# A change to a kernel

A Trainium2 kernel in raw Bass. Each change is traced through the code before it is run; then its result is given, and at the end why.

## The inputs

From the reference program:

~~~python
D_MODEL = 1024
BATCH = 1
SEQ = 256
DEPTH = 2
CHUNK = 64
Q_BLOCK = 128
N_MIXERS = 2
N_RET_LAYERS = (DEPTH + 1) // 2
N_DIFF_LAYERS = DEPTH // 2
MIX_WIDTH = D_MODEL
MEM_LEN = 256
MEM_HEADS = 4
MEM_HEAD_DIM = 64
MEM_WIDTH = MEM_HEADS * MEM_HEAD_DIM
MAIN_WIDTH = MIX_WIDTH - MEM_WIDTH
RET_HEADS = 6
RET_V_DIM = MAIN_WIDTH // RET_HEADS
RET_QK_DIM = RET_V_DIM // 2
DIFF_HEADS = 6
DIFF_HEAD_DIM = MAIN_WIDTH // (2 * DIFF_HEADS)
DIFF_V_DIM = 2 * DIFF_HEAD_DIM
IN_WIDTH = 3 * MAIN_WIDTH + MEM_WIDTH
FFN_DIM = -(-8 * D_MODEL // (3 * 256)) * 256
EPS = 1e-6
DEPTH_2 = 1
HEAD_DIM = 64
SSD_HEADS = 16
SSD_GROUPS = 2
SSD_STATE = 128
SSD_CONV = 4
SSD_CHUNK = 128
SSD_WIDTH = SSD_HEADS * HEAD_DIM
SSD_BC_WIDTH = SSD_GROUPS * SSD_STATE
SSD_XBC_WIDTH = SSD_WIDTH + 2 * SSD_BC_WIDTH
FOX_HEADS = 16
FOX_WIDTH = FOX_HEADS * HEAD_DIM
MIX_WIDTH_2 = SSD_WIDTH + FOX_WIDTH
D_FF = 2816
FFN_CONV = 3
NORM_EPS = 1e-6
Z_END = SSD_WIDTH
XBC_END = Z_END + SSD_XBC_WIDTH
def setup_inputs(seed=0):
    out = dict(first_inputs(seed))
    for name, value in second_inputs(seed + 1).items():
        if name != "x":
            out[name + "_2"] = value
    return out
def setup_inputs(seed=0):
    import zlib
    import numpy as np
    out = dict(_drawn_inputs(seed))
    spreads = {}
    factors = {'mem_norm_w': 8.0,
     'mem_q_norm_w': 8.0,
     'mem_k_norm_w': 8.0,
     'ret_gn_w': 3.983,
     'diff_q_norm_w': 5.045,
     'diff_k_norm_w': 5.384,
     'diff_lambda_q2': 8.0,
     'diff_subln_w': 5.259,
     'norm_mix_w_2': 4.131,
     'ssd_conv_b_2': 14.709,
     'ssd_norm_w_2': 24.561,
     'fox_q_norm_w_2': 22.566,
     'fox_k_norm_w_2': 8.0,
     'norm_ffn_w_2': 5.796,
     'ffn_conv_b_2': 6.099,
     'ssd_d_2': 64.0}
    for name, (base, spread) in spreads.items():
        noise = np.random.default_rng([zlib.crc32(name.encode()), seed]).standard_normal(out[name].shape)
        drawn = base * np.exp(spread * noise) if base else spread * noise
        out[name] = jnp.asarray(drawn.astype(out[name].dtype))
    for name, factor in factors.items():
        out[name] = (out[name] * factor).astype(out[name].dtype)
    return out
~~~

## The kernel

This version passes the check below. Parts that the changes do not touch are left out, as marked.

~~~python
import math
from contextlib import ExitStack
import numpy as np
import concourse.bass as bass
from concourse import mybir
P = 128
T = 256
DM = 1024
KT = DM // P
FF = 2816
FT = FF // P
RING = 4
AHEAD = 3
EPS = 1e-6
MASKED = 1e30
LAMBDA_INIT = 0.8 - 0.6 * math.exp(-0.3)
RET_HEADS = DIFF_HEADS = 6
SSD_HEADS = 16
# ... lines 19 to 27 stand in the diff
         "in2": list(range(8, 20)) + [SMALL] + list(range(8))
         + [t for j in range(4) for t in (20 + 2 * j, 21 + 2 * j, 28 + 2 * j, 29 + 2 * j, 36 + 2 * j, 37 + 2 * j)]}
PARAMS = [("attn0", 8), ("attn1", 8), ("mem", 8), ("ffn0", 8), ("ffn1", 8), ("mix2", 8), ("ffn2", 8),
# ... lines 31 to 34 left out
for _n, _w in PARAMS:
    PCOL[_n] = _at
# ... lines 37 to 43 stand in the diff
    _at += _w
NCONST = _at
def constants():
    c = np.zeros((P, NCONST), np.float32)
    def put(name, a):
        c[:, CCOL[name]:CCOL[name] + a.shape[1]] = a
    put("ident", np.eye(P))
    put("ones1024", np.full((P, P), 1 / 1024))
    put("ones512", np.full((P, P), 1 / 512))
    put("ones128", np.full((P, P), 1 / 128))
# ... lines 54 to 64 stand in the diff
        self.name, self.n, self.blocks, self.ring0, self.out0 = name, n, blocks, ring0, out0
        self.per = len(blocks)
# ... lines 67 to 69 left out
    def tile(self, i, c):
        g = self.ring0 + c
        return g % RING, g + self.body * i
    def out(self, i, c):
        return self.out0 + c // self.per + (self.body // self.per) * i
def phases():
    at, out, all_, widths = 0, 0, {}, []
    for name, n, blocks, body in PHASES:
        p = all_[name] = Phase(name, n, blocks, body, at, out)
        at, out = at + n, out + p.outs
        widths += [b * P for b in blocks] * p.outs
    return all_, widths
def plans():
    plan = {0: [[] for _ in range(28)], 1: [[] for _ in range(28)], 2: [[] for _ in range(61)]}
    def at(layer, slot, kind, *key):
        plan[layer][slot].append((kind, *key))
    def norm(layer, slot, tile, soon=False):
        at(layer, slot, "squares", tile)
        at(layer, slot + 1, "norm", tile)
# ... lines 89 to 91 left out
            plan[layer][slot + 3].insert(0, ("norm_out", tile))
    def unit(layer, slot, kind, h, maps=1):
        at(layer, slot + 2, "values", kind, h)
        for m in range(maps):
            at(layer, slot + 1, "softmax", kind, h, m)
        at(layer, slot + 1, "weights", kind, h)
        for m in range(maps):
            at(layer, slot, "scores", kind, h, m)
# ... lines 100 to 108 left out
    for n, slot in enumerate((5, 6, 9, 10, 13, 14)):
        at(0, slot, "turn", 6 + n)
    for h, slot in enumerate((9, 10, 11, 12, 14, 15)):
# ... lines 112 to 118 left out
    for half_, slot in ((0, 19), (1, 19), (2, 20)):
        at(0, slot, "gate_silu", half_)
    for half_, slot in ((0, 19), (1, 19), (2, 20)):
# ... lines 122 to 129 left out
    for n, slot in enumerate((7, 8, 13, 14, 19, 20)):
        at(1, slot, "turn", 12 + n)
    for h, slot in enumerate((9, 10, 14, 15, 22, 23)):
# ... lines 133 to 146 left out
    for k in (4, 5):
        at(1, 27, "mix", k)
# ... lines 149 to 175 stand in the diff
            at(2, slot + 2, "mix", 4 * g + k)
    return plan
def program(nc, x_in, mem_in, params_in, consts_in, w, out):
    f32, f32r = mybir.dt.float32, mybir.dt.float32r
    ALU, ACT = mybir.AluOpType, mybir.ActivationFunctionType
    AX = mybir.AxisListType.X
    PH, WIDTH = phases()
    PLAN = plans()
    NRING = len(WIDTH)
    MUL, ADD, SUB = ALU.mult, ALU.add, ALU.subtract
    ds = bass.ds
    with ExitStack() as ctx:
        def sb(name, cols, dt=f32):
            return ctx.enter_context(nc.sbuf_tensor(name, [P, cols], dt))
        def sem(name):
            return ctx.enter_context(nc.semaphore(name))
# ... lines 192 to 200 left out
        v_tok = sb("v_tok", 2 * DM)
        x_tok = sb("x_tok", 2 * DM)
        par = sb("par", NPARAM)
        con = sb("con", NCONST)
        scratch = sb("scratch", 4 * T)
# ... lines 206 to 212 stand in the diff
        halo = sb("halo", 2 * 264)
        negmax, rowsum, rrow = sb("negmax", 4), sb("rowsum", 4), sb("rrow", 4)
        lam = sb("lam", 8)
        tmp = sb("tmp", 3072)
        roots_b = sb("roots_b", 512)
# ... lines 218 to 231 stand in the diff
        gate_s, gate, val, prod = (tmp[:, a:a + 512] for a in (0, 512, 1024, 1536))
        conv_out, tap_c, tap_a, tap_b = (tmp[:, a:a + 512] for a in (512, 1024, 2048, 2560))
        w_loaded = [sem(f"w_loaded{s}") for s in range(RING)]
        hi_done = sem("hi_done")
        lo_done = sem("lo_done")
        tile_done = sem("tile_done")
        out_ready = sem("out_ready")
        par_loaded, con_loaded = sem("par_loaded"), sem("con_loaded")
# ... lines 240 to 243 left out
        newton, rstd_done = sem("newton"), sem("rstd_done")
# ... lines 245 to 249 left out
        np_sq, np_ms, np_ln, np_rt, np_nt, np_out = (sem(f"norm_{s}") for s in ("sq", "ms", "ln", "rt", "nt", "out"))
        weighted = sem("weighted")
        tr_ps, tr_out = sem("tr_ps"), sem("tr_out")
        r_dec, r_s, r_pt, r_o, r_out = (sem(f"ret_{s}") for s in ("dec", "s", "pt", "o", "out"))
        r_gate, r_gated = sem("ret_gate"), sem("ret_gated")
        sm_s, sm_b, sm_m, sm_e = (sem(f"soft_{s}") for s in ("s", "b", "m", "e"))
        sm_r, sm_n, sm_t, sm_pt, sm_o, sm_out = (sem(f"soft_{s}") for s in ("r", "n", "t", "pt", "o", "out"))
        mix_hi, mix_lo = sem("mix_hi"), sem("mix_lo")
        lam_in, lam_ps, lam_e, lam_done = sem("lam_in"), sem("lam_ps"), sem("lam_e"), sem("lam_done")
# ... lines 259 to 265 stand in the diff
        block = ctx.enter_context(nc.Block())
        def tile(buf, k, width=T):
            return buf[:, ds(k * T, width)]
        def two(buf, h):
            return buf[:, h * T:(h + 1) * T]
        def pcol(name, k=0, rows=P):
            return par[0:rows, ds(k + PCOL[name], 1)]
        def cmat(name, width=P):
# ... lines 274 to 279 stand in the diff
                 ("attn1", "in1", xw_hi, xw_lo), ("ffn1", "up1", xw_hi, xw_lo), ("mix2", "in2", xw_hi, xw_lo),
                 ("ffn2", "up2", xw_hi, xw_lo)]
        LAST_Q = {0: 1, 1: 3, 2: 5}
        OUT = 1 / (1 - LAMBDA_INIT) ** 2
        SPEC = {(0, 20): ("ones64", 1.0, 0, "memk0", 0), (0, 24): ("ones64", 1.0, 0, "memk1", 0),
# ... lines 285 to 293 left out
        TURN = {(0, 22): (x_tok, 0), (0, 23): (x_tok, P), (0, 26): (x_tok, 2 * P), (0, 27): (x_tok, 3 * P)}
# ... lines 295 to 300 left out
        SLOPE = [2.0 ** (-8.0 * (h + 1) / DIFF_HEADS) for h in range(DIFF_HEADS)]
# ... lines 302 to 308 stand in the diff
            so_far[name] = so_far.get(name, 0) + 1
        for layer in range(3):
# ... lines 311 to 320 left out
        def norm_of(layer, t):
            for a in (t, t - 1):
                if ("norm", ("norm", layer, a)) in number:
                    return norm_no(layer, a)
            return None
        def arrived(eng, layer, t):
# ... lines 327 to 335 left out
            else:
                order = ORDER[f"in{layer}"]
                last = order.index(t)
                eng.wait_ge(out_ready, PH[f"in{layer}"].out0 + last + 1)
        def mixed_tile(eng, layer, k):
# ... lines 341 to 346 left out
            if layer == 2 and k < 8:
                eng.wait_ge(np_out, number["norm", ("group_norm", 2, k // 4)] + 1)
            elif layer == 0 and k < 6:
# ... lines 350 to 355 stand in the diff
        unit_head, unit_ends = {}, {}
        for (name_, key_), n_ in number.items():
# ... lines 358 to 401 left out
        def _(pe):
# ... lines 403 to 444 left out
            def mixed_ready(layer):
# ... lines 446 to 452 stand in the diff
            def bank5_free():
                if issued["turn"]:
# ... lines 455 to 466 stand in the diff
                pe.wait_ge(gs_sum, 4 * g + 4)
                bank4_free()
                mm(bank[4][:, 0:T], cmat("ones512"), gsum, start=True, stop=True).then_inc(np_ms, 1)
                issued["norm"] += 1
            def turn(layer, t):
                arrived(pe, layer, t)
                bank5_free()
                for tt in range(2):
                    last = nc.tensor.transpose(bank[5][:, tt * P:(tt + 1) * P],
# ... lines 476 to 481 left out
            def values_causal(o, v0, v1, p, done):
                mm(o[:, 0:T], v0, p[:, 0:T], start=True, stop=False)
                mm(o[:, P:T], v1, p[:, T:T + P], start=False, stop=True).then_inc(done, 1)
# ... lines 485 to 493 left out
            def ret_out(layer, h):
                pe.wait_ge(r_pt, h + 1)
                pe.wait_ge(tr_out, number["turn", (0, 6 + h)] + 1)
# ... lines 497 to 500 left out
            def scores(layer, kind, h, m):
                n = number["scores", (layer, kind, h, m)]
# ... lines 503 to 536 stand in the diff
                last.then_inc(sm_t, 1)
            def values(layer, kind, h):
                hd = number["weights", (layer, kind, h)]
                t, full = filled(layer, kind, h)
                f = number["fill", (layer, t)]
# ... lines 542 to 557 stand in the diff
                mm(o[:, 0:T], tok(x_tok, c0, 64, 1), p[:, T:2 * T], start=False, stop=True).then_inc(sm_o, 1)
            def c_times_b(layer, _):
                bank4_free()
                bank5_free()
                for g in range(2):
# ... lines 563 to 592 stand in the diff
                        if kind in DO:
# ... lines 594 to 610 left out
        def _(act):
# ... lines 612 to 740 left out
            def ret_out(layer, h):
                act.wait_ge(r_o, h + 1)
                A(tile(u, 37 + h), bank[6][:, 0:T], ACT.Copy).then_inc(r_out, 1)
            def gate_silu(layer, n):
                arrived(act, 0, 13 + 2 * n)
                a = (12 + 2 * n) * T
                A(u[:, a:a + 2 * T], u[:, a:a + 2 * T], ACT.Silu).then_inc(r_gate, 1)
                if n == 2:
                    ln_and_exp()
# ... lines 750 to 756 stand in the diff
                for it, (a, width) in enumerate([(0, T), (T, T)] if kind == "mem" else [(0, P), (P, T)]):
                    c = 2 * (n % 2) + it
                    last = A(p[:, a:a + width], src[:, a:a + width], ACT.Exp, bias=negmax[:, c:c + 1],
                             accum_out=rowsum[:, c:c + 1])
                last.then_inc(sm_e, 1)
            def weights(layer, kind, h):
                hd = number["weights", (layer, kind, h)]
                act.wait_ge(sm_t, hd + 1)
# ... lines 765 to 771 stand in the diff
            def c_times_b(layer, _):
                act.wait_ge(cb_ps, 2)
# ... lines 774 to 793 stand in the diff
                ln_and_exp()
            def ssd_square(layer, t):
                act.wait_ge(ss_g, t + 1)
                if t:
                    act.wait_ge(gs_sum, t)
                if t == 4:
                    act.wait_ge(np_ms, number["norm", ("group_norm", 2, 0)] + 1)
# ... lines 801 to 808 stand in the diff
                        before(c)
# ... lines 810 to 823 left out
            def kv_after(ph, i, c):
                if i == 0:
                    act.wait_ge(x_loaded, 16)
# ... lines 827 to 832 stand in the diff
                    act.wait_ge(lam_ps, 1)
                    A(lam[:, 2:4], bank[5][:, 0:2], ACT.Exp, scale=1024.0).then_inc(lam_e, 1)
# ... lines 835 to 907 left out
        def _(dve):
            V = nc.vector
# ... lines 910 to 1015 left out
            def in_evac(layer):
                def evac(ph, i, c, ps):
                    t = ORDER[ph.name][c]
# ... lines 1019 to 1027 stand in the diff
                        V.tensor_tensor(tile(u, t), ps, rstd[:, :], MUL).then_inc(out_ready, 1)
                return evac
# ... lines 1030 to 1074 left out
            def gated(layer, n):
                dve.wait_ge(r_gate, n + 1)
                dve.wait_ge(np_out, norm_no(0, 37 + 2 * n) + 1)
                a, g = 37 + 2 * n, 12 + 2 * n
                V.tensor_tensor(u[:, a * T:(a + 2) * T], u[:, a * T:(a + 2) * T], u[:, g * T:(g + 2) * T],
                                MUL).then_inc(r_gated, 1)
# ... lines 1081 to 1104 stand in the diff
                last.then_inc(sm_m, 1)
# ... lines 1106 to 1111 left out
            def softmax(layer, kind, h, m):
                n = number["scores", (layer, kind, h, m)]
# ... lines 1114 to 1120 stand in the diff
                    last.then_inc(sm_n, 1)
                elif m == 1:
# ... lines 1123 to 1129 stand in the diff
                    last.then_inc(sm_n, 1)
            def values(layer, kind, h):
                t, full = filled(layer, kind, h)
                if full:
                    dve.wait_ge(sm_o, number["weights", (layer, kind, h)] + 1)
                    V.tensor_copy(tile(u, t), bank[6][:, 0:T]).then_inc(sm_out, 1)
            def small_steps(layer, s):
# ... lines 1137 to 1203 stand in the diff
            for name, width, s_ in carried:
                cols = par[:, PCOL[name]:PCOL[name] + width]
                V.tensor_scalar(cols, cols, -0.5 * s_, None, MUL).then_inc(weighted, 1)
            residual = par[:, PCOL["attn0"]:PCOL["memq0"]]
            V.tensor_scalar(residual, residual, -0.5, None, MUL).then_inc(weighted, 1)
# ... lines 1209 to 1253 left out
def kernel(**inputs):
# ... lines 1255 to 1263 left out
    def in_order(m, name):
        return column_tiles(np.concatenate([m[:, t * P:(t + 1) * P] for t in ORDER[name]], 1))
# ... lines 1266 to 1272 stand in the diff
            (a["w_in"][1], a["w_out"][1], a["w_gate_up"][1], a["w_down"][1]),
            (w_in2, a["w_out_2"][0], a["w_up_2"][0], a["w_down_2"][0])]):
# ... lines 1275 to 1280 left out
    def put(name, v):
        par[0:v.shape[0], PCOL[name]:PCOL[name] + v.shape[1]] = v
# ... lines 1283 to 1294 left out
    put("diffk", twice(a["diff_k_norm_w"][0]))
    put("subln", features(a["diff_subln_w"][0]))
# ... lines 1297 to 1305 stand in the diff
    put("ssdn", features(a["ssd_norm_w_2"][0]))
    put("foxq", twice(a["fox_q_norm_w_2"][0]))
    put("foxk", twice(a["fox_k_norm_w_2"][0]))
    put("conv3", a["ffn_conv_w_2"][0].reshape(3, 2, FT, P).transpose(3, 2, 1, 0).reshape(P, 132))
    put("eps", np.tile(np.array([[EPS, 64 * EPS, EPS / (1 - LAMBDA_INIT) ** 2, 1.0]], np.float32), (P, 1)))
# ... lines 1311 to 1323 left out
~~~

## The check

Each version is built for the chip and then run in the instruction-level simulator with its race detector on. The run must end, and the outputs must be finite and agree with the reference within bounds. A version can fail by a data race, a semaphore race, a deadlock, NaN or inf, wrong values, a read of memory that it has not written, or a refusal by the build. The simulator fills memory that was never written with NaN and refuses most reads of bytes that still belong to an earlier tile.

## Change 1, to the kernel above

~~~diff
--- before.py
+++ after.py
@@ -19,9 +19,9 @@
 PHASES = [("kv", 8, [8], 4),
           ("in0", 20, [8], 20), ("oa0", 8, [6], 8), ("ob0", 8, [2], 4), ("up0", 44, [8], 4), ("down0", 24, [8, 8, 6], 12),
           ("in1", 20, [8], 20), ("oa1", 8, [6], 8), ("ob1", 8, [2], 4), ("up1", 44, [8], 4), ("down1", 24, [8, 8, 6], 12),
-          ("in2", 45, [8], 45), ("oa2", 16, [8, 6], 16), ("ob2", 8, [2], 4), ("up2", 44, [8], 4), ("down2", 24, [8, 8, 6], 12)]
+          ("in2", 45, [8], 45), ("oa2", 16, [8, 4], 16), ("ob2", 8, [4], 4), ("up2", 44, [8], 4), ("down2", 24, [8, 8, 6], 12)]
 OUT_INPUTS = {"oa0": [6, 7, 0, 1, 2, 3], "ob0": [4, 5], "oa1": [6, 7, 0, 1, 2, 3], "ob1": [4, 5],
-              "oa2": list(range(14)), "ob2": [14, 15]}
+              "oa2": list(range(12)), "ob2": list(range(12, 16))}
 SMALL = 44
 ORDER = {"in0": [18, 19, 0, 3, 6, 7, 1, 4, 8, 9, 2, 5, 10, 11, 12, 13, 14, 15, 16, 17],
          "in1": [18, 19] + [t for j in range(3) for t in (2 * j, 2 * j + 1, 6 + 2 * j, 7 + 2 * j, 12 + 2 * j, 13 + 2 * j)],
@@ -37,7 +37,7 @@
     _at += _w
 NPARAM = _at
 CONSTS = [("ident", 128), ("ones1024", 128), ("ones512", 128), ("ones128", 128), ("ones64", 128),
-          ("dist", 384), ("distT", 384), ("causal", 384), ("causalT", 384)]
+          ("dist", 384), ("distT", 384), ("causal", 128), ("pick", 16)]
 CCOL, _at = {}, 0
 for _n, _w in CONSTS:
     CCOL[_n] = _at
@@ -54,11 +54,11 @@
     put("ones64", np.kron(np.eye(2), np.full((64, 64), 1 / 64)))
     i, j = np.arange(T)[:, None], np.arange(T)[None, :]
     dist = np.where(j // 64 <= i // 64, np.abs(i - j), MASKED)
-    causal = np.where(j <= i, 0, -MASKED)
+    causal = np.where(j <= i, 0, -MASKED)[:P, :P]
     put("dist", np.concatenate([dist[:P, :P], dist[P:]], 1))
     put("distT", np.concatenate([dist.T[:P], dist.T[P:, P:]], 1))
-    put("causal", np.concatenate([causal[:P, :P], causal[P:]], 1))
-    put("causalT", np.concatenate([causal.T[:P], causal.T[P:, P:]], 1))
+    put("causal", causal)
+    put("pick", np.kron(np.ones((4, 1)), np.concatenate([np.eye(16), np.zeros((16, 16))])))
     return c
 class Phase:
     def __init__(self, name, n, blocks, body, ring0, out0):
@@ -149,27 +149,32 @@
     for t in range(8):
         at(2, 3 + t, "turn", 8 + t)
     at(2, 13, "cb", 0)
-    for s in range(4):
-        at(2, 13 + (s + 1) // 2, "small", s)
-    for h in range(SSD_HEADS):
-        at(2, 17 + h, "ssd_weights", h)
-        at(2, 17 + h, "ssd_out", h)
-        at(2, 16 + h, "ssd_scores", h)
+    for s, slot in enumerate((13, 14, 14, 15, 15)):
+        at(2, slot, "small", s)
     at(2, 21, "z_silu", 0)
-    for t in range(8):
-        at(2, max(22 + t, 19 + 2 * t), "ssd_gate", t)
-        at(2, max(23 + t, 20 + 2 * t), "ssd_square", t)
+    for p in range(8):
+        a = 17 + 2 * p
+        at(2, a + 3, "ssd_skip", p)
+        at(2, a + 3, "ssd_gate", p)
+        at(2, max(a + 4, 22), "ssd_square", p)
+        at(2, a + 2, "ssd_out", p)
+        for n in range(2):
+            at(2, a + n + 1, "ssd_weights", 2 * p + n)
+            at(2, a + n, "ssd_decay", 2 * p + n)
     for j in range(4):
         a = 21 + 6 * j
         norm(2, a + 2, 20 + 2 * j)
         norm(2, a + 4, 28 + 2 * j)
         at(2, a + 5, "turn", 36 + 2 * j)
         at(2, a + 6, "turn", 37 + 2 * j)
-        for h in range(4):
-            unit(2, a + 7 + h, "fox", 4 * j + h)
         for n in range(2):
-            at(2, a + 10 + 2 * n, "mix", 8 + 2 * j + n)
-    for g, slot in ((0, 28), (1, 40)):
+            p, slot = 2 * j + n, a + 7 + 3 * n
+            at(2, slot, "fox_scores", p)
+            at(2, slot + 1, "fox_probs", p)
+            at(2, slot + 1, "fox_weights", p)
+            at(2, slot + 2, "fox_values", p)
+            at(2, slot + 3, "mix", 8 + p)
+    for g, slot in ((0, 28), (1, 37)):
         at(2, slot, "group_norm", g)
         plan[2][slot + 1].insert(0, ("group_out", g))
         for k in range(4):
@@ -206,7 +211,9 @@
         sq = scratch[:, 0:2 * T]
         sqsum = scratch[:, 2 * T:3 * T]
         logs = scratch[:, 3 * T:4 * T]
-        small = scratch[0:64, :]
+        small = scratch[0:80, :]
+        small_r = sb("small_r", T, f32r)
+        ident_r, mask_r, pick_r = sb("ident_r", P, f32r), sb("mask_r", P, f32r), sb("pick_r", 16, f32r)
         gsum, gsq = sqsum, logs
         cb = u[:, 16 * T:19 * T]
         rstd = sb("rstd", T)
@@ -218,14 +225,15 @@
         bank = [ctx.enter_context(nc.psum_tensor(f"bank{b}", [P, 512], f32)) for b in range(8)]
         def normed(n):
             return roots_b[:, :] if n % 2 else tmp[:, 1024:1536]
-        def probs(n, layer=0):
-            return tmp[:, (n % 2) * 512:(n % 2) * 512 + (384 if layer == 2 else 512)]
-        def probs_t(n, layer):
-            a = (1536, 2688)[n % 2] if layer == 2 else 1536 + (n % 2) * 512
-            return tmp[:, a:a + (384 if layer == 2 else 512)]
-        def small_tok(k):
-            a = 384 + k // P * 512 + k % P
-            return tmp[:, a:a + 1]
+        def probs(n):
+            return tmp[:, (n % 2) * 512:(n % 2) * 512 + 512]
+        def probs_t(n):
+            return tmp[:, 1536 + (n % 2) * 512:2048 + (n % 2) * 512]
+        def fox_p(n):
+            return tmp[:, (n % 2) * 384:(n % 2) * 384 + 384]
+        def fox_pt(n):
+            return tmp[:, (1536, 2688)[n % 2]:(1536, 2688)[n % 2] + 384]
+        tok_neg, tok_dt = tmp[:, 768:800], tmp[:, 800:832]
         decayed = tmp[:, 2560:2944]
         def ssd_w(h):
             return tmp[:, 1920 + (h % 2) * 384:2304 + (h % 2) * 384]
@@ -259,7 +267,10 @@
         small_zero = sem("small_zero")
         dve_small, act_small, pe_small = sem("dve_small"), sem("act_small"), sem("pe_small")
         cb_ps, cb_done = sem("cb_ps"), sem("cb_done")
-        ss_bc, ss_b, ss_e, ss_p, ss_y, ss_s, ss_g = (sem(f"ssd_{s}") for s in ("bc", "b", "e", "p", "y", "s", "g"))
+        ss_bc, ss_e, ss_p, ss_y, ss_s, ss_g = (sem(f"ssd_{s}") for s in ("bc", "e", "p", "y", "s", "g"))
+        fx_s, fx_m, fx_e, fx_r, fx_n, fx_t, fx_pt, fx_o, fx_out = (
+            sem(f"fox_{s}") for s in ("s", "m", "e", "r", "n", "t", "pt", "o", "out"))
+        exact = sem("exact")
         gs_sq, gs_sum = sem("group_sq"), sem("group_sum")
         z_silu = sem("z_silu")
         stored = sem("stored")
@@ -274,6 +285,10 @@
             return con[:, CCOL[name]:CCOL[name] + width]
         def eps(which, rows=P):
             return par[0:rows, PCOL["eps"] + which:PCOL["eps"] + which + 1]
+        def diagonals(b):
+            return b[:, :].rearrange("p (t c) -> p t c", t=2)[:, :, 0:P]
+        def both(m):
+            return m[:, :].unsqueeze(1).to_broadcast([P, 2, P])
         def tok(buf, c0, width, tt):
             return buf[:, tt * DM + c0:tt * DM + c0 + width]
         NORMS = [("mem", "kv", act_hi, act_lo), ("attn0", "in0", xw_hi, xw_lo), ("ffn0", "up0", xw_hi, xw_lo),
@@ -302,7 +317,7 @@
         def filled(layer, kind, h):
             if kind == "diff":
                 return 6 + h, True
-            return (18 if kind == "mem" else 20) + h // 2, h % 2 == 1
+            return 18 + h // 2, h % 2 == 1
         number, so_far = {}, {}
         def count(name, key):
             number[name, key] = so_far.get(name, 0)
@@ -350,6 +365,8 @@
                 eng.wait_ge(r_gated, k // 2 + 1)
             elif layer == 1 and k < 6:
                 eng.wait_ge(np_out, norm_no(1, 64 + 6 + k // 2 * 2) + 1)
+            elif layer == 2:
+                eng.wait_ge(fx_out, k - 8 + 1)
             else:
                 eng.wait_ge(sm_out, number["fill", (layer, t)] + 1)
             return t
@@ -446,7 +463,7 @@
                 return lambda k: pe.wait_ge(mix_lo, number["mix", (layer, k)] + 1)
             def ffn_ready(layer):
                 return lambda k: pe.wait_ge(ffn_lo, FT * layer + k + 1)
-            issued = {"norm": 0, "turn": 0, "weights": 0}
+            issued = {"norm": 0, "turn": 0, "weights": 0, "pair": 0}
             def bank4_free():
                 if issued["norm"]:
                     pe.wait_ge(np_out, issued["norm"])
@@ -455,12 +472,14 @@
                     pe.wait_ge(tr_out, issued["turn"])
                 if issued["weights"]:
                     pe.wait_ge(sm_pt, issued["weights"])
+                if issued["pair"]:
+                    pe.wait_ge(ss_s, issued["pair"])
             def norm(layer, t):
                 n = norm_no(layer, t)
                 pe.wait_ge(np_sq, number["squares", (layer, t)] + 1)
                 bank4_free()
                 if (layer, t) == (2, 20):
-                    pe.wait_ge(act_small, 4)
+                    pe.wait_ge(act_small, 7)
                 mm(bank[4][:, :], cmat(SPEC[layer, t][0]), normed(n), start=True, stop=True).then_inc(np_ms, 1)
                 issued["norm"] = n + 1
             def group_norm(layer, g):
@@ -503,34 +522,60 @@
                 if kind == "mem":
                     q0, k0, r0 = 18 + h // 2, (20 if layer == 0 else 24) + h // 2, 64 * (h % 2)
                     pe.wait_ge(np_out, norm_of(0, k0) + 1)
-                elif kind == "diff":
+                else:
                     q0, k0, r0 = h, 6 + h, 64 * m
                     pe.wait_ge(np_out, norm_of(1, k0) + 1)
-                else:
-                    q0, k0, r0 = 20 + h // 2, 28 + h // 2, 64 * (h % 2)
-                    pe.wait_ge(np_out, norm_of(2, k0) + 1)
                 pe.wait_ge(np_out, norm_of(layer, q0) + 1)
-                if layer == 2:
-                    pe.wait_ge(sm_e, n)
-                elif n >= 2:
+                if n >= 2:
                     pe.wait_ge(sm_e, n - 1)
-                b = bank[2 if layer == 2 else 2 + n % 2]
+                b = bank[2 + n % 2]
                 for it, (a, width) in enumerate([(0, T), (T, T)] if kind == "mem" else [(0, P), (P, T)]):
                     last = mm(b[:, a:a + width], u[r0:r0 + 64, q0 * T + it * P:q0 * T + (it + 1) * P],
-                              u[r0:r0 + 64, k0 * T:k0 * T + width], start=True, stop=kind != "fox")
-                    if kind == "fox":
-                        pick = con[32:48, CCOL["ident"] + 32 + h:CCOL["ident"] + 33 + h].to_broadcast([16, P])
-                        last = mm(b[:, a:a + width], pick, small[32:48, T:T + width], start=False, stop=True)
+                              u[r0:r0 + 64, k0 * T:k0 * T + width], start=True, stop=True)
                 last.then_inc(sm_s, 1)
+            def fox_scores(layer, p):
+                q0, k0 = 20 + p, 28 + p
+                pe.wait_ge(dve_small, 9)
+                pe.wait_ge(np_out, norm_of(2, k0) + 1)
+                pe.wait_ge(np_out, norm_of(2, q0) + 1)
+                if p:
+                    pe.wait_ge(fx_pt, 2 * p)
+                blocks_ = [(0, 0, P), (1, P, T)]
+                for n in range(2):
+                    pick = pick_r[64:128, 2 * p + n:2 * p + n + 1].to_broadcast([64, P])
+                    for it, a, width in blocks_:
+                        mm(bank[2 + n][:, a:a + width], pick, small_r[64:128, 0:width], start=it == 0, stop=False)
+                for it, a, width in blocks_:
+                    for n in range(2):
+                        r0 = 64 * n
+                        mm(bank[2 + n][:, a:a + width], u[r0:r0 + 64, q0 * T + it * P:q0 * T + (it + 1) * P],
+                           u[r0:r0 + 64, k0 * T:k0 * T + width], start=False, stop=False)
+                for n in range(2):
+                    mm(diagonals(bank[2 + n]), ident_r[:, :], both(mask_r), start=False, stop=True).then_inc(fx_s, 1)
+            def fox_weights(layer, p):
+                pe.wait_ge(fx_n, p + 1)
+                for n in range(2):
+                    for d in range(3):
+                        last = nc.tensor.transpose(bank[2 + n][:, d * P:(d + 1) * P],
+                                                   fox_p(n)[:, d * P:(d + 1) * P], cmat("ident"))
+                    last.then_inc(fx_t, 1)
+            def fox_values(layer, p):
+                pe.wait_ge(fx_pt, 2 * p + 2)
+                pe.wait_ge(tr_out, number["turn", (2, 36 + p)] + 1)
+                if p:
+                    pe.wait_ge(fx_out, p)
+                for tt, (q, width) in enumerate(((0, T), (P, P))):
+                    for n in range(2):
+                        last = mm(bank[6][64 * n:64 * n + 64, q:T], tok(v_tok, (2 * p + n) * 64, 64, tt),
+                                  fox_pt(n)[:, tt * T:tt * T + width], start=tt == 0, stop=tt == 1)
+                last.then_inc(fx_o, 1)
             def weights(layer, kind, h):
                 hd = number["weights", (layer, kind, h)]
                 n = number["scores", (layer, kind, h, 1 if kind == "diff" else 0)]
                 pe.wait_ge(sm_n, hd + 1)
                 bank5_free()
                 issued["weights"] = hd + 1
-                if layer == 2 and h == 0:
-                    pe.wait_ge(cb_done, 2)
-                p = probs(n, layer)
+                p = probs(n)
                 blocks_ = [0, 2, 1, 3] if kind == "mem" else [0, 1, 2]
                 for s, d in enumerate(blocks_):
                     last = nc.tensor.transpose(bank[5][:, d * P:(d + 1) * P], p[:, s * P:(s + 1) * P], cmat("ident"))
@@ -542,16 +587,12 @@
                 pe.wait_ge(sm_pt, hd + 1)
                 if f:
                     pe.wait_ge(sm_out, f)
-                o, p = bank[6], probs_t(hd, layer)
+                o, p = bank[6], probs_t(hd)
                 if kind == "diff":
                     pe.wait_ge(tr_out, number["turn", (1, 12 + h)] + 1)
                     values_causal(o, tok(v_tok, h * P, P, 0), tok(v_tok, h * P, P, 1), p, sm_o)
                     return
                 o = o[64 * (h % 2):64 * (h % 2) + 64, :]
-                if kind == "fox":
-                    pe.wait_ge(tr_out, number["turn", (2, 36 + h // 2)] + 1)
-                    values_causal(o, tok(v_tok, h * 64, 64, 0), tok(v_tok, h * 64, 64, 1), p, sm_o)
-                    return
                 c0 = (0 if layer == 0 else 2 * P) + h * 64
                 pe.wait_ge(tr_out, number["turn", (0, (22 if layer == 0 else 26) + h // 2)] + 1)
                 mm(o[:, 0:T], tok(x_tok, c0, 64, 0), p[:, 0:T], start=True, stop=False)
@@ -563,30 +604,41 @@
                     arrived(pe, 2, 18 + g)
                     keys_first(bank[4 + g], u[:, (16 + g) * T:(17 + g) * T], u[:, (18 + g) * T:(19 + g) * T], cb_ps)
             def small_steps(layer, s):
-                if s != 3:
+                if s != 4:
                     return
                 pe.wait_ge(cb_done, 2)
-                pe.wait_ge(dve_small, 9)
-                ident = con[0:64, CCOL["ident"]:CCOL["ident"] + 64]
+                pe.wait_ge(dve_small, 7)
+                ident = con[0:16, CCOL["ident"]:CCOL["ident"] + 16]
                 for k, c0 in enumerate((0, 2 * T)):
                     for tt in range(2):
-                        last = nc.tensor.transpose(bank[4][:, k * P + tt * 64:k * P + (tt + 1) * 64],
-                                                   small[:, c0 + tt * P:c0 + (tt + 1) * P], ident)
+                        a = 32 * k + 16 * tt
+                        last = nc.tensor.transpose(bank[4][:, a:a + 16], small[0:16, c0 + tt * P:c0 + (tt + 1) * P], ident)
                 last.then_inc(pe_small, 1)
-            def ssd_scores(layer, h):
-                if h:
-                    pe.wait_ge(ss_b, h)
-                pick = con[0:16, CCOL["ident"] + h:CCOL["ident"] + h + 1].to_broadcast([16, P])
-                mm(bank[3][:, 0:T], pick, small[0:16, 0:T], start=True, stop=True).then_inc(ss_bc, 1)
-            def ssd_out(layer, h):
-                pe.wait_ge(ss_p, h + 1)
-                if h % 2 == 0 and h:
-                    pe.wait_ge(ss_s, h // 2)
-                o = bank[7][64 * (h % 2):64 * (h % 2) + 64, :]
-                values_causal(o, tok(x_tok, h * 64, 64, 0), tok(x_tok, h * 64, 64, 1), ssd_w(h), ss_y)
+            def ssd_decay(layer, h):
+                pe.wait_ge(dve_small, 9)
+                if h == 0:
+                    pe.wait_ge(rstd_done, 6)
+                else:
+                    pe.wait_ge(ss_e, h)
+                pick = pick_r[0:64, h:h + 1].to_broadcast([64, P])
+                mm(bank[7][:, 0:T], pick, small_r[0:64, 0:T], start=True, stop=False)
+                mm(bank[7][:, T:T + P], pick, small_r[0:64, P:T], start=False, stop=False)
+                mm(diagonals(bank[7]), mask_r[:, :], both(ident_r), start=False, stop=True).then_inc(ss_bc, 1)
+            def ssd_out(layer, p):
+                pe.wait_ge(ss_p, 2 * p + 2)
+                if p == 0:
+                    pe.wait_ge(cb_done, 2)
+                bank5_free()
+                issued["pair"] = p + 1
+                for tt, (q, width) in enumerate(((0, T), (P, P))):
+                    for n in range(2):
+                        last = mm(bank[5][64 * n:64 * n + 64, q:T], tok(x_tok, (2 * p + n) * 64, 64, tt),
+                                  ssd_w(n)[:, tt * T:tt * T + width], start=tt == 0, stop=tt == 1)
+                last.then_inc(ss_y, 1)
             DO = {"norm": norm, "group_norm": group_norm, "turn": turn, "ret_scores": ret_scores, "ret_out": ret_out,
                   "scores": scores, "weights": weights, "values": values, "cb": c_times_b, "small": small_steps,
-                  "ssd_scores": ssd_scores, "ssd_out": ssd_out}
+                  "ssd_decay": ssd_decay, "ssd_out": ssd_out, "fox_scores": fox_scores,
+                  "fox_weights": fox_weights, "fox_values": fox_values}
             def follow(layer, slot0):
                 def then(c):
                     for kind, *key in PLAN[layer][slot0 + c]:
@@ -750,7 +802,7 @@
             def scores(layer, kind, h, m):
                 n = number["scores", (layer, kind, h, m)]
                 act.wait_ge(sm_m, n + 1)
-                p = probs(n, layer)
+                p = probs(n)
                 src = bank[2 + n % 2] if kind == "mem" else p
                 if kind == "mem" and n >= 2:
                     act.wait_ge(sm_t, unit_head[n - 2] + 1)
@@ -765,7 +817,7 @@
                 if hd >= 2:
                     act.wait_ge(sm_o, hd - 1)
                 width = 512 if kind == "mem" else 384
-                A(probs_t(hd, layer)[:, 0:width], bank[5][:, 0:width], ACT.Copy).then_inc(sm_pt, 1)
+                A(probs_t(hd)[:, 0:width], bank[5][:, 0:width], ACT.Copy).then_inc(sm_pt, 1)
             def mix(layer, k):
                 t = mixed_tile(act, layer, k)
                 A(tile(act_hi, k), tile(u, t), ACT.Copy).then_inc(mix_hi, 1)
@@ -774,20 +826,49 @@
                 for g in range(2):
                     A(cb[:, g * 384:(g + 1) * 384], bank[4 + g][:, 0:384], ACT.Copy).then_inc(cb_done, 1)
             def small_steps(layer, s):
-                neg = small[:, T:2 * T]
+                z, neg = small[:, 0:T], small[:, T:2 * T]
                 if s == 1:
-                    act.wait_ge(dve_small, 3)
+                    act.wait_ge(dve_small, 2)
                     A(neg, neg, ACT.Exp).then_inc(act_small, 1)
                     act.wait_ge(act_small, 1)
-                    A(neg, neg, ACT.Ln, bias=eps(3, 64)).then_inc(act_small, 1)
-                    A(lam[0:64, 5:6], pcol("a_log", 0, 64), ACT.Exp).then_inc(act_small, 1)
+                    A(neg, neg, ACT.Ln, bias=eps(3, 80)).then_inc(act_small, 1)
+                    A(lam[0:16, 5:6], pcol("a_log", 0, 16), ACT.Exp).then_inc(act_small, 1)
                 if s == 3:
+                    act.wait_ge(dve_small, 7)
+                    A(small_r[0:16, :], z[0:16], ACT.Copy).then_inc(act_small, 1)
+                    A(small_r[64:80, :], z[64:80], ACT.Copy, scale=-1.0).then_inc(act_small, 1)
+                if s == 4:
                     act.wait_ge(pe_small, 1)
-                    A(tmp[:, 0:1024].rearrange("p (k c) -> p k c", k=2)[:, :, 384:512],
-                      bank[4][:, 0:256].rearrange("p (k c) -> p k c", k=2), ACT.Copy).then_inc(act_small, 1)
-            def ssd_scores(layer, h):
-                act.wait_ge(ss_b, h + 1)
-                A(ssd_w(h), ssd_w(h), ACT.Exp).then_inc(ss_e, 1)
+                    A(tok_neg, bank[4][:, 0:32], ACT.Copy, scale=-1.0).then_inc(act_small, 1)
+                    A(tok_dt, bank[4][:, 32:64], ACT.Copy).then_inc(act_small, 1)
+            def ssd_decay(layer, h):
+                act.wait_ge(ss_bc, h + 1)
+                if h == 0:
+                    act.wait_ge(act_small, 7)
+                if h >= 2:
+                    act.wait_ge(ss_y, h // 2)
+                for tt, (a, width) in enumerate(((0, T), (T, P))):
+                    last = A(ssd_w(h)[:, a:a + width], bank[7][:, a:a + width], ACT.Exp,
+                             bias=tok_neg[:, 16 * tt + h:16 * tt + h + 1])
+                last.then_inc(ss_e, 1)
+            def fox_scores(layer, p):
+                for n in range(2):
+                    act.wait_ge(fx_m, 2 * p + n + 1)
+                    for it, (a, width) in enumerate([(0, P), (P, T)]):
+                        c = 2 * n + it
+                        last = A(fox_p(n)[:, a:a + width], bank[2 + n][:, a:a + width], ACT.Exp,
+                                 bias=negmax[:, c:c + 1], accum_out=rowsum[:, c:c + 1])
+                    last.then_inc(fx_e, 1)
+            def fox_weights(layer, p):
+                for n in range(2):
+                    act.wait_ge(fx_t, 2 * p + n + 1)
+                    if p:
+                        act.wait_ge(fx_o, p)
+                    A(fox_pt(n), bank[2 + n][:, 0:384], ACT.Copy).then_inc(fx_pt, 1)
+            def exact_copies():
+                act.wait_ge(con_loaded, 16)
+                for dst, name, width in ((ident_r, "ident", P), (mask_r, "causal", P), (pick_r, "pick", 16)):
+                    A(dst[:, :], cmat(name, width), ACT.Copy).then_inc(exact, 1)
             def silu_z(layer, _):
                 arrived(act, 2, 7)
                 A(u[:, 0:8 * T], u[:, 0:8 * T], ACT.Silu).then_inc(z_silu, 1)
@@ -801,8 +882,8 @@
                 A(gsq if t % 4 else gsum, tile(u, 8 + t), ACT.Square).then_inc(gs_sq, 1)
             DO = {"squares": squares, "norm": norm, "group_norm": group_norm, "turn": turn, "decays": decays,
                   "ret_out": ret_out, "gate_silu": gate_silu, "scores": scores, "weights": weights, "mix": mix,
-                  "cb": c_times_b, "small": small_steps, "ssd_scores": ssd_scores, "z_silu": silu_z,
-                  "ssd_square": ssd_square}
+                  "cb": c_times_b, "small": small_steps, "ssd_decay": ssd_decay, "z_silu": silu_z,
+                  "ssd_square": ssd_square, "fox_scores": fox_scores, "fox_weights": fox_weights}
             def follow(layer, slot0, before=None):
                 def after(ph, i, c):
                     if before:
@@ -827,6 +908,7 @@
                     for m in (2 * c, 2 * c + 1):
                         stream(1, m, x)
             run("kv", kv_after, 0, unrolled=True)
+            exact_copies()
             for layer in range(3):
                 q = LAST_Q[layer]
                 if layer == 1:
@@ -1019,9 +1101,8 @@
                     if t == SMALL:
                         dve.wait_ge(ss_done, 6 * KT)
                         dve.wait_ge(rstd_done, 6)
-                        V.memset(small, 0.0).then_inc(small_zero, 1)
-                        dve.wait_ge(small_zero, 1)
-                        V.tensor_tensor(small[:, 0:T], ps[0:64, :], rstd[0:64, :], MUL).then_inc(out_ready, 1)
+                        V.memset(small[:, 3 * T:4 * T], 0.0).then_inc(small_zero, 1)
+                        V.tensor_tensor(small[:, 0:T], ps[0:80, :], rstd[0:80, :], MUL).then_inc(out_ready, 1)
                     elif layer == 2 and c < 12:
                         halo_evac(ph, i, c, ps)
                     else:
@@ -1081,24 +1162,17 @@
             def scores(layer, kind, h, m):
                 n = number["scores", (layer, kind, h, m)]
                 dve.wait_ge(sm_s, n + 1)
-                b, c = bank[2 if layer == 2 else 2 + n % 2], 2 * (n % 2)
+                b, c = bank[2 + n % 2], 2 * (n % 2)
                 if kind == "mem":
                     V.tensor_reduce(negmax[:, c:c + 2], b[:, :].rearrange("p (t c) -> p t c", t=2), AX, ALU.max,
                                     negate=True).then_inc(sm_m, 1)
                     return
-                s = probs(n, layer)
+                s = probs(n)
                 if unit_ends[n - 2]:
                     dve.wait_ge(sm_t, unit_head[n - 2] + 1)
                 else:
                     dve.wait_ge(sm_n, unit_head[n - 2] + 1)
-                if kind == "diff":
-                    V.scalar_tensor_tensor(s[:, 0:384], cmat("dist", 384), -SLOPE[h], b[:, 0:384], MUL, ADD).then_inc(sm_b, 2)
-                else:
-                    for it, (a, width) in enumerate([(0, P), (P, T)]):
-                        mask = con[:, CCOL["causal"] + a:CCOL["causal"] + a + width]
-                        k = it * 64 + 32 + h
-                        V.scalar_tensor_tensor(s[:, a:a + width], b[:, a:a + width], small_tok(k), mask,
-                                               ADD, ADD).then_inc(sm_b, 1)
+                V.scalar_tensor_tensor(s[:, 0:384], cmat("dist", 384), -SLOPE[h], b[:, 0:384], MUL, ADD).then_inc(sm_b, 2)
                 dve.wait_ge(sm_b, 2 * number["biased", (layer, kind, h, m)] + 2)
                 for it, (a, width) in enumerate([(0, P), (P, T)]):
                     last = V.tensor_reduce(negmax[:, c + it:c + it + 1], s[:, a:a + width], AX, ALU.max, negate=True)
@@ -1114,7 +1188,7 @@
                 dve.wait_ge(sm_e, n + 1)
                 c = 2 * (n % 2)
                 small_op(V.reciprocal(rrow[:, c:c + 2], rowsum[:, c:c + 2]))
-                p = probs(n, layer)
+                p = probs(n)
                 if kind != "diff":
                     for it, (a, width) in enumerate([(0, T), (T, T)] if kind == "mem" else [(0, P), (P, T)]):
                         last = V.tensor_scalar(p[:, a:a + width], p[:, a:a + width], rrow[:, c + it:c + it + 1], None, MUL)
@@ -1123,7 +1197,7 @@
                     small_op(V.tensor_scalar(rrow[:, c:c + 2], rrow[:, c:c + 2], lam[:, 4:5], None, MUL))
                     small_op(*[V.tensor_scalar(p[:, a:a + width], p[:, a:a + width], rrow[:, c + it:c + it + 1], None, MUL)
                                for it, (a, width) in enumerate([(0, P), (P, T)])])
-                    first, c0 = probs(n - 1, layer), 2 * ((n - 1) % 2)
+                    first, c0 = probs(n - 1), 2 * ((n - 1) % 2)
                     for it, (a, width) in enumerate([(0, P), (P, T)]):
                         last = V.scalar_tensor_tensor(p[:, a:a + width], first[:, a:a + width],
                                                       rrow[:, c0 + it:c0 + it + 1], p[:, a:a + width], MUL, ADD)
@@ -1137,67 +1211,78 @@
                 z, neg, dt, lg = (small[:, k * T:(k + 1) * T] for k in range(4))
                 if s == 0:
                     dve.wait_ge(out_ready, PH["in2"].out0 + 13)
-                    V.tensor_scalar(z, z, pcol("small_b", 0, 64), None, ADD).then_inc(dve_small, 1)
+                    V.tensor_scalar(z, z, pcol("small_b", 0, 80), None, ADD).then_inc(dve_small, 1)
                     dve.wait_ge(dve_small, 1)
-                    V.scalar_tensor_tensor(neg, z, -1.0, z, MUL, ALU.min).then_inc(dve_small, 2)
+                    V.scalar_tensor_tensor(neg, z, -1.0, z, MUL, ALU.min).then_inc(dve_small, 1)
                 if s == 2:
                     dve.wait_ge(act_small, 3)
+                    dve.wait_ge(small_zero, 2)
                     V.scalar_tensor_tensor(dt[0:16], z[0:16], 0.0, neg[0:16], ALU.max, ADD).then_inc(dve_small, 1)
-                    V.scalar_tensor_tensor(lg[32:64], z[32:64], 0.0, neg[32:64], ALU.min, SUB).then_inc(dve_small, 1)
-                    dve.wait_ge(dve_small, 5)
+                    V.scalar_tensor_tensor(lg[64:80], z[64:80], 0.0, neg[64:80], ALU.min, SUB).then_inc(dve_small, 1)
+                    dve.wait_ge(dve_small, 4)
                     V.tensor_scalar(lg[0:16], dt[0:16], lam[0:16, 5:6], -1.0, MUL, MUL).then_inc(dve_small, 1)
                     V.memset(neg, 1.0).then_inc(dve_small, 1)
-                    dve.wait_ge(dve_small, 7)
+                    dve.wait_ge(dve_small, 6)
                     V.tensor_tensor_scan(z, neg, lg, 0.0, MUL, ADD).then_inc(dve_small, 1)
-                    dve.wait_ge(dve_small, 8)
-                    V.tensor_scalar(neg, z, -1.0, None, MUL).then_inc(dve_small, 1)
-            def ssd_scores(layer, h):
+                if s == 3:
+                    dve.wait_ge(act_small, 5)
+                    V.tensor_tensor(small_r[32:48, :], z[0:16], small_r[0:16, :].bitcast(f32), SUB).then_inc(dve_small, 1)
+                    V.scalar_tensor_tensor(small_r[96:112, :], z[64:80], -1.0, small_r[64:80, :].bitcast(f32),
+                                           MUL, SUB).then_inc(dve_small, 1)
+            def ssd_weights(layer, h):
                 s = ssd_w(h)
                 if h == 0:
-                    dve.wait_ge(act_small, 4)
                     dve.wait_ge(cb_done, 2)
-                dve.wait_ge(ss_bc, h + 1)
-                if h >= 2:
-                    dve.wait_ge(ss_y, h - 1)
-                for st, (a, q0, width) in enumerate([(0, 0, T), (T, P, P)]):
-                    k = st * 64 + h
-                    last = V.scalar_tensor_tensor(s[:, a:a + width], bank[3][:, q0:q0 + width], small_tok(k),
-                                                  con[:, CCOL["causalT"] + a:CCOL["causalT"] + a + width], SUB, ADD)
-                last.then_inc(ss_b, 1)
-            def ssd_weights(layer, h):
-                s = ssd_w(h)
                 dve.wait_ge(ss_e, h + 1)
                 g = h // 8
-                for st, (a, width) in enumerate([(0, T), (T, P)]):
-                    k = P + st * 64 + h
-                    last = V.scalar_tensor_tensor(s[:, a:a + width], s[:, a:a + width],
-                                                  small_tok(k), cb[:, g * 384 + a:g * 384 + a + width], MUL, MUL)
+                for tt, (a, width) in enumerate([(0, T), (T, P)]):
+                    k = 16 * tt + h
+                    last = V.scalar_tensor_tensor(s[:, a:a + width], s[:, a:a + width], tok_dt[:, k:k + 1],
+                                                  cb[:, g * 384 + a:g * 384 + a + width], MUL, MUL)
                 last.then_inc(ss_p, 1)
-            def ssd_out(layer, h):
-                if h % 2 == 0:
-                    return
-                t = h // 2
-                dve.wait_ge(ss_y, 2 * t + 2)
+            def ssd_skip(layer, t):
+                dve.wait_ge(ss_y, t + 1)
                 y = tile(u, 8 + t)
-                V.scalar_tensor_tensor(y, y, pcol("skip", t), bank[7][:, 0:T], MUL, ADD).then_inc(ss_s, 1)
+                V.scalar_tensor_tensor(y, y, pcol("skip", t), bank[5][:, 0:T], MUL, ADD).then_inc(ss_s, 1)
+            def fox_scores(layer, p):
+                for n in range(2):
+                    dve.wait_ge(fx_s, 2 * p + n + 1)
+                    for it, (a, width) in enumerate([(0, P), (P, T)]):
+                        c = 2 * n + it
+                        last = V.tensor_reduce(negmax[:, c:c + 1], bank[2 + n][:, a:a + width], AX, ALU.max, negate=True)
+                    last.then_inc(fx_m, 1)
+            def fox_probs(layer, p):
+                dve.wait_ge(fx_e, 2 * p + 2)
+                V.reciprocal(rrow[:, :], rowsum[:, :]).then_inc(fx_r, 1)
+                dve.wait_ge(fx_r, p + 1)
+                for n in range(2):
+                    for it, (a, width) in enumerate([(0, P), (P, T)]):
+                        w_ = fox_p(n)[:, a:a + width]
+                        last = V.tensor_scalar(w_, w_, rrow[:, 2 * n + it:2 * n + it + 1], None, MUL)
+                last.then_inc(fx_n, 1)
+            def fox_values(layer, p):
+                dve.wait_ge(fx_o, p + 1)
+                V.tensor_copy(tile(u, 20 + p), bank[6][:, 0:T]).then_inc(fx_out, 1)
             def ssd_gate(layer, t):
                 dve.wait_ge(ss_s, t + 1)
                 dve.wait_ge(z_silu, 1)
                 y = tile(u, 8 + t)
                 V.tensor_tensor(y, y, tile(u, t), MUL).then_inc(ss_g, 1)
             DO = {"norm_out": norm_out, "norm_soon": norm_out, "group_out": group_out, "ret_scores": ret_scores, "gated": gated, "scores": scores,
-                  "softmax": softmax, "values": values, "small": small_steps, "ssd_scores": ssd_scores,
-                  "ssd_weights": ssd_weights, "ssd_out": ssd_out, "ssd_gate": ssd_gate}
+                  "softmax": softmax, "values": values, "small": small_steps, "ssd_weights": ssd_weights,
+                  "ssd_skip": ssd_skip, "ssd_gate": ssd_gate, "fox_scores": fox_scores, "fox_probs": fox_probs,
+                  "fox_values": fox_values}
             def follow(layer, slot0, kinds):
                 def steps(ph, i, c):
                     for kind, *key in PLAN[layer][slot0 + c]:
                         if kind in kinds:
                             DO[kind](layer, *key)
                 return steps
-            EARLY = {"norm_out", "softmax", "ssd_weights"}
+            EARLY = {"norm_out", "softmax", "ssd_weights", "ssd_skip", "fox_probs"}
             MIDDLE = {"norm_soon", "group_out"}
             LATE = set(DO) - EARLY - MIDDLE
             V.memset(halo[:, :], 0.0).then_inc(halo_zero, 1)
+            V.memset(small_r[:, :].bitcast(f32), 0.0).then_inc(small_zero, 1)
             dve.wait_ge(par_loaded, 16)
             carried = [("memq0", 2, 64.0), ("memk0", 2, 1.0), ("gn", 6, 1.0), ("diffq", 1, 64.0), ("diffk", 1, 1.0),
                        ("subln", 1, OUT), ("ssdn", 8, 1.0), ("foxq", 1, 64.0), ("foxk", 1, 1.0)]
@@ -1266,7 +1351,7 @@
     w_in2 = a["w_in_2"][0]
     small = np.zeros((DM, P), np.float32)
     small[:, 0:16] = w_in2[:, 2560:2576]
-    small[:, 32:48] = w_in2[:, 5648:5664]
+    small[:, 64:80] = w_in2[:, 5648:5664]
     w_in2 = np.concatenate([w_in2[:, 0:2560], w_in2[:, 2576:5648], small], 1)
     for l, (w_in, w_out, w_up, w_down) in enumerate([
             (a["w_in"][0], a["w_out"][0], a["w_gate_up"][0], a["w_down"][0]),
@@ -1297,9 +1382,9 @@
     put("lam", np.stack([a[f"diff_lambda_{n}"][0] for n in ("q1", "k1", "q2", "k2")], 1))
     put("conv4", a["ssd_conv_w_2"][0].reshape(4, 12, P).transpose(2, 1, 0).reshape(P, 48))
     put("convb", features(a["ssd_conv_b_2"][0]))
-    bias = np.zeros((64, 1), np.float32)
+    bias = np.zeros((80, 1), np.float32)
     bias[0:16, 0] = a["ssd_dt_bias_2"][0]
-    bias[32:48, 0] = a["fox_f_bias_2"][0]
+    bias[64:80, 0] = a["fox_f_bias_2"][0]
     put("small_b", bias)
     put("a_log", a["ssd_a_log_2"][0].reshape(16, 1))
     put("skip", features(np.repeat(a["ssd_d_2"][0], 64)))
~~~

### Trace

1. Hunks in order.
 - PHASES and OUT_INPUTS: `oa2` blocks [8, 4], `ob2` block [4], split 12 + 4.
 - Constants: `causal` 128 wide, `causalT` gone, `pick` of 16 columns added.
 - Plan: five `small` steps; `ssd_*` by pair; `fox_*` kinds; second group norm at slot 37.
 - Buffers: `small` is 80 rows; `small_r`, `ident_r`, `mask_r`, `pick_r` added; `fox_p`, `fox_pt`, `tok_neg`, `tok_dt` lie in `tmp`.
 - Semaphores: `ss_b` removed; `fx_*` and `exact` added.
 - PE: bank 5 takes SSD outputs, bank 7 decays, banks 2 and 3 the fox pair.
 - ACT: small steps, decays, fox exponentials, `exact_copies`.
 - DVE: small steps, `ssd_skip`, fox steps, two memsets on `small_zero`.
 - Host: the forget columns and bias move to 64:80.

2. Phases: `oa2` has 8+4 = 12 inputs and `ob2` 4, matching `range(12)` and `range(12, 16)`. Mix 12 to 15 are fox p 4 to 7; the last lands at slot 39+7+3+3 = 52 of 61. The new columns total 256+128+128+16 = 528, the constants give back 624, so SBUF shrinks.

3. Is `pick` aligned with `small_r`? The kron yields an identity at rows 0:16, 32:48, 64:80, 96:112 and zeros between. `small_r` gets high parts at 0:16 and 64:80, residues at 32:48 and 96:112, and zeros elsewhere from the first memset. Rows 0:64 sum to the SSD cumulative sum, rows 64:128 to the negated forget sum. Every operand starts at 0, 32, 64 or 96. The two SBUF inputs of each subtraction share a quadrant, which is the condition the Trainium skill (VectorE) asks for.

4. Small counts. DVE: s0 gives 1, 2; s2 gives 3, 4, then 5, 6, then the scan 7; s3 gives 8, 9. ACT: s1 gives 1 to 3, s3 gives 4, 5, s4 gives 6, 7. ACT s1 waits 2, ACT s3 waits 7, DVE s3 waits 5, PE s4 waits 7, PE decays wait 9, and `norm` (2, 20) waits 7. All agree. `dve.wait_ge(small_zero, 2)` covers both memsets, and `lg` rows 16:64 are zero for the scan. `dt` rows 16:80 are no longer cleared, but the transposes take `small[0:16, ...]` only.

5. Bank 7, h = 0. The first matmul starts over columns 0:256, the second writes 256:384 without start into cleared bits and so overwrites, the third adds the mask on 0:128 and 256:384. `lhsT = mask_r` against identity gives the transpose of `causal`, right for keys on partitions. Prior use of bank 7 is guarded by `rstd_done, 6`; later trips by `ss_e, h`.

6. ACT decay h = 2 waits `ss_y` 1 before reusing `ssd_w(0)`; h = 15 waits 7. PE slot 19 holds `ssd_out` 0 before `ssd_decay` 2, and `ssd_out` 0 needs `ss_p` 2 from `ssd_weights` 1 early in slot 19. No cycle.

7. Bank 5: does a turn meet an undrained pair? `bank5_free` waits `ss_s` to `issued["pair"]`. At slot 27, `ssd_out` 4 precedes turn 37, which then needs `ss_s` 5 from `ssd_skip` 4, early in DVE slot 28. That skip needs `ss_y` 5, already issued, and stands ahead of `ssd_weights` 10. At slot 33, `ssd_out` 7, then `fox_values` 1, then turn 39: DVE's late `fox_values` 1 gets its `fx_o` before the turn blocks, so DVE reaches `ssd_skip` 7 at slot 34. The cb contents of bank 5 are guarded by `cb_done, 2`.

8. `ssd_gate` 0 now sits at slot 20, but `z_silu` at slot 21. Can DVE stall there for good? ACT's `z_silu` waits for tile 7, index 20 of the order, whose evacuation is an in-projection step of the same slot. ACT's slot 20 needs decay 3, which needs PE only, and `z_silu` is first in slot 21. If the evacuation precedes the late steps, this ends; the DVE loop that sets that order is left out.

9. Group norm 1 at slot 37. PE's `bank4_free` needs the norm of slot 36, output early in DVE slot 38. DVE's late slot 37 is `fox_scores` 3, which PE issues before `group_norm` because the j loop appends first. The norm of slot 38 then needs `group_out`, a middle step of slot 38 that needs no later PE work. `squares` of slot 37 comes on ACT before `group_norm`; its own waits are left out. Squares of group 1 end with p = 7 at slot 35.

10. Fox pair. In each bank one start at it = 0 clears the bits, and the following writes overwrite or add as the Trainium skill (PSUM) states. `diagonals` covers 0:128 and 256:384, exactly the two diagonal blocks of [0:128] and [128:384]. The head matmuls alternate row groups 0 and 64 across banks 2 and 3. Between the row-64 picks into bank 2 and the row-0 matmul into bank 2 stand two row-64 matmuls into bank 3, so differing row tiles are not adjacent on one bank.

11. Fox handshakes. DVE reads bank 2 only after `fx_s` 2p+1, when PE's remaining work is in bank 3. ACT follows `fx_m`, PE transposes after `fx_n`, ACT copies after `fx_t`, and the next pair waits `fx_pt` 2p. `fx_o` and `fx_out` guard `fox_pt` and bank 6. The two heads use partitions 0:64 and 64:128, separate zero regions. `rowsum` is read before the next pair's `fx_m`, and `negmax` is rewritten after `fx_e` 2p.

12. `tmp` ranges: `fox_p` 0:768, token columns 768:832, normed 1024:1536, `fox_pt` 1536:1920 and 2688:3072, `ssd_w` 1920:2688. None overlap. The earlier conv buffers there are retired through the `out_ready` and `dve_small` chain.

13. No printed line waits on `exact`. Does PE read `mask_r` unordered? PE waits `dve_small` 9, DVE behind it waits `act_small` 5, and ACT increments that after the copies. ACT's queue is strict FIFO per the Trainium skill, and the kernel signals groups by their last instruction throughout, so the chain covers the copies.

14. f32r operands pair with f32r on both sides of every new matmul; ACT and DVE write them as f32r. Only the zero fill goes through a `bitcast(f32)`, and zero is exact either way. Two f32r parts keep the cumulative sums close, and -1e30 survives rounding for exp to give 0.

15. No fault follows from the printed lines. The riskiest new access is PE's read of `small_r` and `mask_r`, closed by `pe.wait_ge(dve_small, 9)`. The residual risks are the slot 20 and 37 orders with left-out loops and the builder's view of the bitcast zero fill. The forecast is a pass.

Verdict before the run: it passes the check (chance of passing: 75 in 100).

### Result

The version failed with a data race.

~~~text
PsumBankConflict: PSUM bank conflict (core 0): PE WRITE(bank2) and the earlier PE WRITE(bank2) both use PSUM bank 2, partitions 0-31, and nothing orders them: the earlier instruction is PE instruction #5685 and engine PE is only synchronized with PE instructions through #5654. PSUM collision: two Tensor Engine matmuls from different row tiles (stationary operands at SBUF partitions 64 and 0, tiling mode 64x128) write the same PSUM bank quadrant (partitions 0-127 and 0-127) without ordering. The PE array runs different row tiles of one tiling mode concurrently; on trn2 this is NRT error 1004 (PSUM_COLLISION) at 4 or more fp32 columns per matmul and silently wrong sums at 1-2 columns.
Prior Instruction I-5911 :  PE Matmult out=[dt.float32@bank2_set+128:[[512, 128], [1, 256]]] in=[dt.float32r@small_r_set+16384:[[256, 64], [1, 256]], dt.float32r@pick_r_set+1024:[[16, 64], [0, 128]]] start_tensor_calc=False stop_tensor_calc=False tile_size=(64, 128) tile_position=(64, 0) 
Current Instruction I-5914 :  PE Matmult out=[dt.float32@bank2_set:[[512, 128], [1, 128]]] in=[dt.float32@u_set+7168:[[11264, 64], [1, 128]], dt.float32@u_set+5120:[[11264, 64], [1, 128]]] start_tensor_calc=False stop_tensor_calc=False tile_size=(64, 128) tile_position=(0, 0) 
~~~

## Trying a fix

The message names two bank 2 writes of pair 0. The earlier, I-5911, is the `it` = 1 pick, stationary `pick_r[64:128, ...]`, tile position (64, 0). The current, I-5914, is the first head matmul, stationary at partition 0, tile position (0, 0). Both use mode 64x128. Step 10 saw the two bank 3 picks between them, but those order nothing. The fault came with `pick_r[64:128, ...]` feeding bank 2, whose head has `r0` = 0. A repair must keep differing row tiles of one mode off a bank, or add a wait or an explicit drain. Full 128-row picks need no wait: `pick` gets 32 columns, with the forget columns zero in rows 0:64. Bank 3 needs no cure, since `r0` = 64 there. `ssd_decay` mixes row tile 0 with full tiles only.

~~~diff
--- before.py
+++ after.py
@@ -38,5 +38,5 @@
 NPARAM = _at
 CONSTS = [("ident", 128), ("ones1024", 128), ("ones512", 128), ("ones128", 128), ("ones64", 128),
-          ("dist", 384), ("distT", 384), ("causal", 128), ("pick", 16)]
+          ("dist", 384), ("distT", 384), ("causal", 128), ("pick", 32)]
 CCOL, _at = {}, 0
 for _n, _w in CONSTS:
@@ -59,5 +59,5 @@
     put("distT", np.concatenate([dist.T[:P], dist.T[P:, P:]], 1))
     put("causal", causal)
-    put("pick", np.kron(np.ones((4, 1)), np.concatenate([np.eye(16), np.zeros((16, 16))])))
+    put("pick", np.kron(np.eye(2), np.kron(np.ones((2, 1)), np.concatenate([np.eye(16), np.zeros((16, 16))]))))
     return c
 class Phase:
@@ -214,5 +214,5 @@
         small = scratch[0:80, :]
         small_r = sb("small_r", T, f32r)
-        ident_r, mask_r, pick_r = sb("ident_r", P, f32r), sb("mask_r", P, f32r), sb("pick_r", 16, f32r)
+        ident_r, mask_r, pick_r = sb("ident_r", P, f32r), sb("mask_r", P, f32r), sb("pick_r", 32, f32r)
         gsum, gsq = sqsum, logs
         cb = u[:, 16 * T:19 * T]
@@ -543,7 +543,7 @@
                 blocks_ = [(0, 0, P), (1, P, T)]
                 for n in range(2):
-                    pick = pick_r[64:128, 2 * p + n:2 * p + n + 1].to_broadcast([64, P])
+                    pick = pick_r[:, 16 + 2 * p + n:17 + 2 * p + n].to_broadcast([P, P])
                     for it, a, width in blocks_:
-                        mm(bank[2 + n][:, a:a + width], pick, small_r[64:128, 0:width], start=it == 0, stop=False)
+                        mm(bank[2 + n][:, a:a + width], pick, small_r[:, 0:width], start=it == 0, stop=False)
                 for it, a, width in blocks_:
                     for n in range(2):
@@ -868,5 +868,5 @@
             def exact_copies():
                 act.wait_ge(con_loaded, 16)
-                for dst, name, width in ((ident_r, "ident", P), (mask_r, "causal", P), (pick_r, "pick", 16)):
+                for dst, name, width in ((ident_r, "ident", P), (mask_r, "causal", P), (pick_r, "pick", 32)):
                     A(dst[:, :], cmat(name, width), ACT.Copy).then_inc(exact, 1)
             def silu_z(layer, _):
~~~

Within a pair, bank 2 now receives full-row tiles and row tile 0, and bank 3 full-row tiles and row tile 64, so no two row tiles of one mode meet. Rows 0:64 of `small_r` are written before `dve_small` 9 and are multiplied by exact zeros. The constants and `pick_r` grow by 16 columns each, inside the space the change gave back. Later fox steps or the slot orders may still hide a fault, so a pass is likely but not certain. Chance of passing: 80 in 100.

The patched version passed the check.

The run confirms that widening the picks cures the race and uncovers no later fault in the check; the patched version was not run on a chip. No wait is added, and the paired fox heads and the `small_r` split stay. What is given up is the half-height fox pick: each now spans 128 rows, the added 64 all multiplied by zeros, with 16 more columns in the constants and in `pick_r`.

## Why change 1 failed

The rule is in the Trainium skill's PSUM page: different row tiles of one tiling mode must not write one bank × quadrant at the same time, and software must order them. Disjoint columns do not exempt a pair.

Before the change, `pe.wait_ge(sm_e, n)` stood between one head and the next in bank 2, so head matmuls at rows 0 and 64 were ordered. The pick within a head had 16 rows from partition 32, so it did not share the head's 64-row shape.

The hazard is real on trn2: error 1004, or silently wrong sums. Whether this pair would overlap on a chip was not run; it is uncertain, because matmuls start in program order and the two bank 3 picks between them use the earlier pick's row tile.

The trace in hindsight. Step 10 went wrong. It found the very pair, then closed it with "so differing row tiles are not adjacent on one bank". Adjacency is not the rule: matmuls to another bank synchronize nothing. The check that was missing is which wait lies between `pick_r[64:128, ...]` into `bank[2 + n]` and `u[r0:r0 + 64, ...]` with `r0` = 0 into the same bank. The printed function has none: its waits all come before the first pick.

Step 15 inherited the error: its "No fault follows from the printed lines" was false, since the pair stands in the printed `fox_scores`, and it named the `small_r` and `mask_r` reads as the riskiest access instead. Steps 8 and 9 left loop orders open, and the patched version, which leaves those plan lines alone, ran to its end in the simulator.

To carry over. When a change puts matmuls with fewer than 128 contraction rows into a PSUM bank, in one accumulation group or in several, list the start partition and row count of each operand per PSUM bank. Two different row tiles of one mode in the same bank × quadrant need between them an explicit drain or a wait, direct or through a chain, that shows the first has completed, whatever columns they write and whatever matmuls to other banks stand in between.
